# A change to a kernel

A Trainium2 kernel in raw Bass. Each change is traced through the code before it is run; then its result is given, and at the end why.

## The inputs

From the reference program:

~~~python
D_MODEL = 1024
BATCH = 1
SEQ = 256
DEPTH = 2
N_MEM = 256
RMS_EPS = 1e-6
MAX_POS_OFFSET = 1024
MASK_VALUE = -1e30
SSM_GROUPS = 32
SSM_GROUP_CH = 16
SSM_WIDTH = SSM_GROUPS * SSM_GROUP_CH
SSM_STATE = 64
MLA_HEADS = 8
MLA_Q_RANK = 512
MLA_KV_RANK = 256
MLA_NOPE = 64
MLA_ROPE = 32
MLA_V = 64
MLA_WIDTH = MLA_HEADS * MLA_V
ROPE_THETA = 10000.0
Q_BLOCK = 128
HG_HEADS = 4
HG_DK = 128
HG_DV = 128
HG_WIDTH = HG_HEADS * HG_DK
HG_CHUNK = 64
X_HEADS = 4
X_HEAD_DIM = 128
X_WIDTH = X_HEADS * X_HEAD_DIM
D_FF = -(-(8 * D_MODEL) // (3 * 256)) * 256
N_BRANCH = 3
IN_SPLITS = [SSM_WIDTH, MLA_Q_RANK, MLA_KV_RANK, MLA_ROPE,
             HG_HEADS * HG_DK, HG_HEADS * HG_DK, HG_HEADS * HG_DV, HG_HEADS * HG_DV,
             N_BRANCH * D_MODEL]
D_IN = sum(IN_SPLITS)
HEAD_DIM = 64
A_HEADS = 8
A_KV = 1
A_WINDOW = 128
A_QBLOCK = 128
B_HEADS = 8
B_KV = 2
CMP_LEN = 32
CMP_STRIDE = 16
CMP_HIDDEN = 256
SLC_LEN = 64
SLC_TOPN = 8
WIN_LEN = 512
B_QBLOCK = 128
C_HEADS = 16
def setup_inputs(seed=0):
    out = dict(first_inputs(seed))
    for name, value in second_inputs(seed + 1).items():
        if name != "x":
            out[name + "_2"] = value
    return out
def setup_inputs(seed=0):
    import zlib
    import numpy as np
    out = dict(_drawn_inputs(seed))
    spreads = {}
    factors = {'ssm_lam_re': 64.0,
     'ssm_lam_im': 3.712,
     'ssm_b_re': 5.275,
     'ssm_b_im': 5.169,
     'ssm_c_re': 5.256,
     'ssm_c_im': 5.194,
     'ssm_log_step': 3.943,
     'mla_q_norm': 8.0,
     'mla_kv_norm': 4.61,
     'norm_cross': 7.441,
     'norm_mem': 4.862,
     'b_ada_2': 8.0,
     'norm_g_2': 8.0,
     'a_sinks_2': 22.211,
     'cmp_pe_k_2': 8.0,
     'cmp_w1_k_2': 5.437,
     'cmp_w2_k_2': 5.116,
     'cmp_pe_v_2': 8.0,
     'final_g_2': 7.38}
    for name, (base, spread) in spreads.items():
        noise = np.random.default_rng([zlib.crc32(name.encode()), seed]).standard_normal(out[name].shape)
        drawn = base * np.exp(spread * noise) if base else spread * noise
        out[name] = __import__('jax').numpy.asarray(drawn.astype(out[name].dtype))
    for name, factor in factors.items():
        out[name] = (out[name] * factor).astype(out[name].dtype)
    return out
~~~

## The kernel

This version passes the check below. Parts that the changes do not touch are left out, as marked.

~~~python
from contextlib import ExitStack
import itertools
import math
import numpy as np
import concourse.bass as bass
from concourse import mybir
F32 = mybir.dt.float32
I32 = mybir.dt.int32
U8 = mybir.dt.uint8
ALU = mybir.AluOpType
ACT = mybir.ActivationFunctionType
AXX = mybir.AxisListType.X
# ... lines 13 to 79 left out
    at, cols, n = {}, [], 0
    for name, a in parts.items():
        at[name] = (n, n + a.shape[1])
# ... lines 83 to 99 left out
        self.at = {n: first + i for i, n in enumerate(names)}
# ... lines 101 to 129 left out
        self.at = {p[0]: i for i, p in enumerate(pieces)}
# ... lines 131 to 178 left out
class Attention:
    def __init__(self, units, jobs, ojobs, sems, probs, turned, stats, ident, base=0):
        self.u, self.jobs, self.ojobs = units, jobs, ojobs
        self.negmax_ready, self.rows_ready = sems
        self.probs, self.turned, self.stats, self.ident = probs, turned, stats, ident
# ... lines 184 to 188 left out
    def pe(self, nc, pe, i, between):
# ... lines 190 to 198 left out
        if 0 <= i - LAG < len(self.u):
            j = i - LAG
            u = self.u[j]
            b = self.jobs.begin(pe, f"{u['name']} turned")
# ... lines 203 to 209 left out
        if 0 <= i - LAG - 1 < len(self.u):
# ... lines 211 to 216 left out
            self.jobs.evacuated(pe, f"{u['name']} turned")
# ... lines 218 to 220 left out
            for s, v in enumerate(vs):
                n = v.shape[0]
                t0 = P if s and u["keys"][0] <= P else 0
                ins = nc.tensor.matmul(b[:, t0:S], v, self.turned[0:n, j % 2, s, t0:S],
# ... lines 225 to 227 left out
    def act(self, nc, act, i):
        if 0 <= i - LAG < len(self.u):
            j = i - LAG
            u = self.u[j]
            b = self.jobs.full(act, f"{u['name']} turned")
            n = min(P, u["keys"][0])
            ins = nc.scalar.activation(self.turned[0:n, j % 2, 0, :], b[0:n, 0:S], ACT.Copy)
            if u["keys"][1] > P:
                t0 = P if u["keys"][0] <= P else 0
                ins = nc.scalar.activation(self.turned[:, j % 2, 1, t0:S], b[:, S + t0:2 * S], ACT.Copy)
            self.jobs.release(ins, f"{u['name']} turned")
# ... lines 239 to 297 left out
PAIR_LAG = 2
class PairAttention:
    def __init__(self, units, jobs, ojobs, sems, psum, scratch, stats, ident, base=0):
        self.u, self.jobs, self.ojobs, self.psum = units, jobs, ojobs, psum
        self.negmax_ready, self.rows_ready = sems
        self.probs, self.turned = scratch
        self.stats, self.ident, self.base = stats, ident, base
        self.steps = len(units) + PAIR_LAG + 1
# ... lines 306 to 308 left out
    def row(self, i, h, t, n):
        at = 768 * (i % (PAIR_LAG + 1)) + (128 * h if t == 0 else 256 + 256 * h)
        return self.probs[:, at:at + n]
    def column(self, i, s):
        at = 768 * (i % 2) + 512 * s
        return self.turned[:, at:at + (256 if s else 512)].rearrange("p (h t) -> p h t", h=2)
    def banks(self, name):
        b = [self.jobs.at[f"{name} scores {n}"] % WORK_BANKS for n in range(2)]
        if b[1]:
            return [(self.psum[:, b[0]:b[0] + 2, :], slice(0, 2))]
        return [(self.psum[:, b[n]:b[n] + 1, :], slice(n, n + 1)) for n in range(2)]
    def bank(self, name, n):
        return self.jobs.bank(self.jobs.at[f"{name} scores {n}"] % WORK_BANKS)
    def pe(self, nc, pe, i):
        if 0 <= i - PAIR_LAG - 1 < len(self.u):
            self.outputs(nc, pe, i - PAIR_LAG - 1)
        if i < len(self.u):
            self.scores(nc, pe, (i,))
        if 0 <= i - PAIR_LAG < len(self.u):
            self.turn(nc, pe, i - PAIR_LAG)
    def outputs(self, nc, pe, j):
# ... lines 330 to 334 left out
        for s in range(len(vs)):
            self.jobs.evacuated(pe, f"{u['name']} turned {s}")
# ... lines 337 to 351 left out
        for at in range(last + 1):
# ... lines 353 to 361 left out
    def turn(self, nc, pe, j):
        u = self.u[j]
        for s in range(-(-u["keys"][1] // P)):
            b = self.jobs.begin(pe, f"{u['name']} turned {s}")
# ... lines 366 to 375 left out
    def act(self, nc, act, i):
        if 0 <= i - PAIR_LAG < len(self.u):
            self.copies(nc, act, i - PAIR_LAG)
        if i < len(self.u):
            self.exponentials(nc, act, i)
    def copies(self, nc, act, j):
        u = self.u[j]
        for s in range(-(-u["keys"][1] // P)):
            b = self.jobs.full(act, f"{u['name']} turned {s}")
# ... lines 385 to 388 left out
            self.jobs.release(ins, f"{u['name']} turned {s}")
# ... lines 390 to 403 left out
    def dve(self, nc, dve, link, i):
# ... lines 405 to 408 left out
        if 0 <= i - PAIR_LAG - 1 < len(self.u):
            self.stored(nc, dve, i - PAIR_LAG - 1)
# ... lines 411 to 466 left out
def pair_jobs(units, fill=None):
    names = []
    for i in range(len(units) + PAIR_LAG + 1):
        if i < len(units):
            names += [f"{units[i]} scores {n}" for n in range(2)]
        if 0 <= i - PAIR_LAG < len(units):
            u = units[i - PAIR_LAG]
            names += [f"{u} turned {s}" for s in range(1 if u.endswith("cmp") else 2)]
        names += [x for x in (fill or {}).get(i, []) if not x.startswith(("silu", "part"))]
    return names
def tensor_helpers(nc, pe, jobs, ojobs, ring, m):
# ... lines 478 to 487 left out
    def sum_squares_after(name, source, squares, before, summed, nth, outputs, between=None):
# ... lines 489 to 542 left out
    def ada_turned(layer, n):
        b = ojobs.begin(pe, f"ada{layer}{n} turned")
# ... lines 545 to 550 left out
def ada_store(V, dve, link, m, ojobs, layer, n):
    name = f"ada{layer}{n} turned"
# ... lines 553 to 555 left out
    at = ROWS["b_ada"][0] + 4 * n
# ... lines 557 to 574 left out
def attention_jobs(units, fill=None):
    names = []
    for i in range(len(units) + LAG + 1):
# ... lines 578 to 580 left out
        if 0 <= i - LAG < len(units):
            names.append(f"{units[i - LAG]} turned")
# ... lines 583 to 626 left out
def layer_plan(layer, before):
# ... lines 628 to 647 left out
    for _, turned, scored, fill in MLA_VISITS:
        names += [f"{MLA_UNITS[i]} turned {s}" for i in turned for s in range(2)]
# ... lines 650 to 659 left out
def layer_o_plan(layer):
    names = ["square latents", "hg out 0", "hg out 1", "ssm out 0", "ssm out 1"] + [f"mla heads{c}" for c in range(4)]
    names += ["square xc", "mem heads0", "mem heads1", "square xf"]
    return names + [f"ada{l}{n} turned" for l, n in ADA_GAP[layer]]
# ... lines 664 to 722 left out
        at, n = ROWS[name]
# ... lines 724 to 749 left out
def first_block_layer(nc, block, layer, a, m, sems, books):
# ... lines 751 to 755 left out
    sig, next_sig = sems["named"][layer], sems["named"][layer + 1]
# ... lines 757 to 804 left out
    probs, turned = m["probs"], m["turned"]
# ... lines 806 to 809 left out
        at, _ = ROWS[name]
# ... lines 811 to 877 left out
        at = down_half(half, g)
# ... lines 879 to 888 left out
    for c in range(MLA_H // 2):
        def strip(h, width, c=c):
            at = width * ((2 * c + h) % (P // width))
            return slice(at, at + width)
# ... lines 893 to 917 left out
    mem = Attention(mem_units, jobs, ojobs, att_sems, probs, turned, m["stats"], ident,
                    base=layer * UNITS + len(mla_units))
    @block.tensor
    def _(pe):
# ... lines 922 to 983 left out
        for n, part in enumerate(("re", "im")):
            b = jobs.begin(pe, f"bT {part}")
# ... lines 986 to 989 left out
        for n, part in enumerate(("re", "im")):
            b = jobs.begin(pe, f"cT {part}")
# ... lines 992 to 1043 left out
        def level_job(level):
# ... lines 1045 to 1048 left out
            for h in range(HG_H):
# ... lines 1050 to 1056 left out
                else:
                    for t, g in itertools.product(range(TT), range(2)):
                        at = slice(t * P + HALF * g, t * P + HALF * g + HALF)
                        whole = slice(h * S + at.start, h * S + at.stop)
# ... lines 1061 to 1091 left out
        def ssm_in(i):
# ... lines 1093 to 1099 left out
            for c in range(2):
                for n in range(GROUP):
                    at = slice(32 * n, 32 * n + 32)
# ... lines 1103 to 1106 left out
        def ssm_out(i):
# ... lines 1108 to 1110 left out
            for nth, (w, by, part) in enumerate(((0, 0, 0), (2, 1, 1), (1, 1, 0), (1, 0, 1))):
                for n in range(GROUP):
                    at = slice(32 * n, 32 * n + 32)
                    ins = nc.tensor.matmul(ssm_out.bank[at, (i % 2) * S:(i % 2) * S + S], cT[:, w, i, at],
                                           products[(2 * i + n // 2) % 3][by][:, n % 2, part, :],
# ... lines 1116 to 1202 left out
        for outputs, turned, scored, names in MLA_VISITS:
            for i in outputs:
                mla.outputs(nc, pe, i)
            for i in turned:
# ... lines 1207 to 1284 left out
        for part in ADA_GAP[layer]:
            ada_turned(*part)
# ... lines 1287 to 1340 left out
    def _(act):
# ... lines 1342 to 1357 left out
        if layer == 0:
# ... lines 1359 to 1361 left out
            for half in range(2):
                at = slice(half * D // 2, (half + 1) * D // 2)
# ... lines 1364 to 1373 left out
        root(rstd[:, 0:S], "square x", slice(0, S), D).then_inc(sig["root"], 1)
# ... lines 1375 to 1428 left out
        if layer == 0:
            root(rstd[:, S:2 * S], "square mem", slice(0, S), D).then_inc(sig["mem_root"], 1)
        for n in range(2):
            copy(f"hq{n}", hq[:, n * 512:(n + 1) * 512], func=ACT.Silu)
        nc.scalar.activation(c_act, col("c", 0, KT), ACT.Silu).then_inc(sig["c_silu"], 1)
# ... lines 1434 to 1465 left out
        for n in range(len(HG_STEPS)):
# ... lines 1467 to 1477 left out
            if n == 6:
                tables(0)
                root(rstd[:, 0:S], "square latents", slice(0, S), QR, ojobs)
                root(rstd[:, S:2 * S], "square latents", slice(S, 2 * S), KVR, ojobs).then_inc(sig["root"], 1)
                act.wait_ge(sig["units_made"], len(EARLY))
                nc.scalar.activation(hg, hg, ACT.Silu)
# ... lines 1484 to 1492 left out
        for n in range(2):
            root(E[1][:, n * 512:(n + 1) * 512], f"hg square {n}", slice(0, 512), P).then_inc(sig["root"], 1)
# ... lines 1495 to 1517 left out
        for _, turned, scored, _ in MLA_VISITS:
            for i in turned:
# ... lines 1520 to 1552 left out
        root(rstd[:, 0:S], "square xc", slice(0, S), D, ojobs).then_inc(sig["root"], 1)
# ... lines 1554 to 1562 left out
        root(rstd[:, 0:S], "square xf", slice(0, S), D, ojobs).then_inc(sig["root"], 1)
# ... lines 1564 to 1575 left out
        for u in range(FF_STEPS + DOWN_STEPS):
# ... lines 1577 to 1583 left out
            if u < FF_STEPS:
                act.wait_ge(sig["combined"], u + 1)
                nc.scalar.activation(whole[:, 0], whole[:, 0], ACT.Silu).then_inc(sig["gate_silu"], 1)
# ... lines 1587 to 1611 left out
    def _(dve):
# ... lines 1613 to 1671 left out
        refine("square x", 1, [(slice(0, S), rstd[:, 0:S], D)])
# ... lines 1673 to 1708 left out
        def inputs_made():
# ... lines 1710 to 1717 left out
            for c, op in enumerate((ALU.subtract, ALU.add)):
                dst = Bm[c].rearrange("p (j g h) -> p j g h", j=NPAIR, g=2)
                for g in range(2):
                    at = slice(64 * g, 64 * g + 64)
# ... lines 1722 to 1738 left out
        for h in range(HG_H):
            at = slice(h * S, (h + 1) * S)
# ... lines 1741 to 1752 left out
        if layer == 0:
            refine("square mem", 1, [(slice(0, S), rstd[:, S:2 * S], D)], signal="mem_root")
# ... lines 1755 to 1876 left out
        for n in range(len(HG_STEPS)):
# ... lines 1878 to 1918 left out
            if n == 7:
                early_store("hg d")
                refine("square latents", 2, [(slice(0, S), rstd[:, 0:S], QR),
                                             (slice(S, 2 * S), rstd[:, S:2 * S], KVR)], ojobs)
# ... lines 1923 to 1925 left out
        for t, A in enumerate((A0, A1)):
            for g in range(2):
                at = slice(HALF * g, HALF * g + HALF)
# ... lines 1929 to 1931 left out
        def hg_gate():
            for n in range(2):
                at = slice(n * 512, (n + 1) * 512)
                refine(f"hg square {n}", 3 + n, [(slice(0, 512), E[1][:, at], P)])
# ... lines 1936 to 2057 left out
        for _, turned, scored, _ in MLA_VISITS:
# ... lines 2059 to 2131 left out
        def residual(prefix, before=None):
# ... lines 2133 to 2177 left out
        refine("square xc", 5, [(slice(0, S), rstd[:, 0:S], D)], ojobs)
# ... lines 2179 to 2204 left out
        def mix_down(u, which):
            c = u - FF_STEPS
            def quarter(m_, half, g):
                w = ring.arrived(dve, f"down{c}.{g}")
                at = slice(down_half(half, g).start - 8 * g, down_half(half, g).stop - 8 * g)
# ... lines 2210 to 2240 left out
        refine("square xf", 6, [(slice(0, S), rstd[:, 0:S], D)], ojobs)
# ... lines 2242 to 2267 left out
            jobs.evacuated(dve, f"c{u}")
            b = jobs.full(dve, f"d{u}")
            jobs.release(V.tensor_tensor(whole[:, :, 0, 1, :], by_two(four), by_two(b[:, 0:S]), ALU.add), f"d{u}")
            jobs.evacuated(dve, f"d{u}")
            dve.sem_inc(sig["combined"], 1)
            if u + 1 < FF_STEPS:
                mix_ff(u + 1, (3,))
            dve.wait_ge(sig["gate_silu"], u + 1)
            link(V.tensor_tensor(ffT[:, 2 * u:2 * u + 2, :].rearrange("p m (n t) -> p m n t", n=2), whole[:, 0],
                                 whole[:, 1], ALU.mult))
            dve.sem_inc(sig["ff_ready"], 1)
            if u in (4, 8):
                mix_down_tokens(u // 4 - 1, range(4))
            if u == 9:
                mix_down_tokens(2, (0,))
            if u < 2:
                ada_store(V, dve, link, m, ojobs, *ADA_GAP[layer][u])
        mix_down_tokens(2, (1, 2, 3))
        for u in range(FF_STEPS, FF_STEPS + DOWN_STEPS):
            mix_down(u, (3,))
            c = 2 * (u - FF_STEPS)
            x = [[xT[:, c + m_, n * P:(n + 1) * P] for n in range(2)] for m_ in range(2)]
            def add(to, what):
                return V.tensor_tensor(to, to, what, ALU.add)
            dve.wait_ge(sig["parts_copied"], UNITS_AHEAD + u + 1)
            b = jobs.full(dve, f"a{u}")
            link(add(x[0][0], one[:, 0:P]))
            jobs.release(add(x[0][0], b[:, S:S + P]), f"a{u}")
            b = jobs.full(dve, f"b{u}")
            link(V.tensor_tensor(two[:, 0:P], one[:, 0:P], b[:, 0:P], ALU.add))
            jobs.release(V.tensor_tensor(four[:, 0:P], two[:, 0:P], b[:, S:S + P], ALU.add), f"b{u}")
            if u + 1 < FF_STEPS + DOWN_STEPS:
                mix_down(u + 1, (0, 1))
            jobs.evacuated(dve, f"b{u}")
            add(x[0][1], four[:, 0:P])
            link(add(x[1][1], four[:, 0:P]))
            link(add(x[1][0], two[:, 0:P]))
            b = jobs.full(dve, f"c{u}")
            add(x[1][1], b[:, 0:P])
            link(add(x[1][0], b[:, 0:P]))
            jobs.release(add(x[1][0], b[:, S:S + P]), f"c{u}")
            if u + 1 < FF_STEPS + DOWN_STEPS:
                mix_down(u + 1, (2,))
            if u == FF_STEPS + 1:
                if layer == 0:
                    params("next params", m["par"][1], next_sig["par_ready"])
                    norm_memory(later_mem, 1, next_sig["mem_normed"])
                else:
                    b = jobs.full(dve, "next params")
                    jobs.release(V.tensor_copy(m["par2"][:, 0:NROWS2], b[:, 0:NROWS2]), "next params")
                    jobs.evacuated(dve, "next params")
                    dve.sem_inc(next_sig["par_ready"], 1)
            if u == FF_STEPS + DOWN_STEPS - 1:
                add_squares(V, dve, link, next_sig["squares"], next_sig["summed"], lambda c: hT[:, 2 * c:2 * c + 2, :], 0)
                if layer:
                    add_squares(V, dve, link, next_sig["gained"], next_sig["gained_summed"], m["gained_pair"], 0)
            b = jobs.full(dve, f"d{u}")
            jobs.release(add(x[0][1], b[:, 0:P]), f"d{u}")
            for job in "acd":
                jobs.evacuated(dve, f"{job}{u}")
            dve.sem_inc(sig["down_added"], 1)
A_UNITS = [f"a{c}" for c in range(4)]
B_UNITS = [f"b{c} {branch}" for c in range(4) for branch in ("slc", "win", "cmp")]
# ... lines 2331 to 2339 stand in the diff
          8: ["part 0", "part 1"], 9: ["part 2"]}
SEVENS = ["V0", "Z0", "V1", "Z1"]
# ... lines 2342 to 2348 stand in the diff
SECOND_O += [f"ada1{n} turned" for n in (4, 5)] + [f"c heads{c}" for c in range(8)] + ["square 3"]
EVEN_TILES = [slice(2 * c, 2 * c + 2) for c in range(4)]
ODD_TILES = EVEN_TILES[0:3] + [slice(6, 7), slice(7, 8)]
ROWS2 = {}
for _name, _n in (("nfinal", 8), ("ng0", 8), ("ng1", 8), ("final", 8), ("pe_k", 16), ("pe_v", 16)):
    ROWS2[_name] = (sum(n for _, n in ROWS2.values()), _n)
NROWS2 = sum(n for _, n in ROWS2.values())
def second_plan():
    names = ["ada04", "square 0", "square 1", "ada05", "ada10", "qa0", "qa1", "ka"]
    names += ["kw", "va", "vw"] + pair_jobs(AB_UNITS, AB_FILL)
    names += [f"even out{c}" for c in range(4)]
    names += ["ada14", "ada15", ] + ODD_FIRST
    names += pair_jobs(C_UNITS, C_FILL)
    names += [f"odd out{c}" for c in range(5)] + [f"final{n}" for n in range(4)]
    return names
def second_pieces(a):
    out = []
    def piece(key, w, k0, kt, c0, cols, last, of=0):
        source = [w[of, k0 * P:(k0 + kt) * P, c0:c0 + cols].rearrange("(k p) n -> p k n", p=P)]
        out.append((key, source, kt, cols, last, 1))
    def wide(key, w, c0, cols, last, of=0):
        for h in range(2):
            piece(f"{key}.{h}", w, 4 * h, 4, c0, cols, last, of)
    def ada(layer, n):
        wide(f"ada{layer}{n}", a["w_ada_2"], 512 * n, 512, f"ada{layer}{n}", layer)
    for part in ADA_FIRST:
        ada(*part)
    w = a["w_in_even_2"]
    wide("qa", w, E_QA, 512, "qa1")
    wide("kva", w, E_KA, 128, "ka")
    wide("kvwg", w, E_KW, 280, "vw")
    wide("kvcs", w, E_KC, 512, "vs")
    wide("qb", w, E_QB, 512, "qb1")
    for x in "vk":
        for n in range(2):
            piece(f"w1{x}.{n}", a[f"cmp_w1_{x}_2"], 8 * n, 8, 0, CMP_H, f"hidden {x}")
    wide("zb", w, E_ZB, 512, "zb3")
    wide("za", w, E_ZA, 512, "za3")
    for n in (1, 2, 3):
        ada(1, n)
    for n in range(2):
        wide(f"even out{n}", a["w_out_even_2"], 512 * n, 512, f"even out{2 * n + 1}")
    for n in (4, 5):
        ada(1, n)
    w = a["w_in_odd_2"]
    def seven(key, w, c0):
        for h in range(2):
            piece(f"{key}.{h}", w, 4 * h, 4, c0, 512, f"{key.upper()} {'cd'[h]}")
    wide("q0", w, 0, 512, "q1")
    wide("k0", w, 1024, 512, "k1")
    seven("v0", w, 2048)
    seven("z0", w, 3072)
    wide("q1", w, 512, 512, "q3")
    wide("k1", w, 1536, 512, "k3")
    seven("v1", w, 2560)
    seven("z1", w, 3584)
    for n in range(2):
        wide(f"odd out{n}", a["w_out_odd_2"], 512 * n, 512, f"odd out{(1, 4)[n]}")
    return out
NPARAM2 = len(ROWS2)
def load_second_params(eng, a, m, param_in):
    rows = m["rows2"]
    def param(dst, src):
        eng.dma_start(dst, src).then_inc(param_in, 16)
    def row(name, src):
        at, n = ROWS2[name]
# ... lines 2415 to 2422 left out
def second_block(nc, block, a, m, sems, books, out):
# ... lines 2424 to 2427 left out
    sig = sems["named"][DEPTH]
# ... lines 2429 to 2433 left out
    probs, turned = m["probs"], m["turned"]
# ... lines 2435 to 2460 left out
    hidden = [G[:, 5552 + 256 * i:5808 + 256 * i] for i in range(2)]
# ... lines 2462 to 2467 left out
        at, _ = ROWS2[name]
# ... lines 2469 to 2477 left out
    c_out = G[:, 2048:3584].rearrange("p (k t) -> p k t", t=S)
# ... lines 2479 to 2484 left out
    def unit(name, c, q, k, masks, v, out_, store, keys=(P, S), **more):
        half = (slice(0, 64), slice(64, P))
# ... lines 2487 to 2507 left out
    for c in range(4):
        g = c // 2
        for i, (k, v) in enumerate(((kS[:, g, :], [vS[:, s, g, :] for s in range(TT)]),
# ... lines 2511 to 2515 left out
            b_units.append(unit(B_UNITS[3 * c + i], c, qb, k, masks, v, (f"b heads{c}", i == 0, i == 2), stored(4, c),
                                gate=lambda h, c=c, i=i: gl[:, :, 3 * (2 * c + h) + (i + 1) % 3],
                                wait=roped(3 + g, *(("k cmp",) if i == 2 else ())),
                                v_wait=copied(("vs", "vw", "v cmp")[i]), **more))
    c_units = [unit(C_UNITS[c], c, qO, kO[:, c, :], causal, [vO[:, s, c * P:(c + 1) * P] for s in range(TT)],
                    (f"c heads{c}", True, True), raw_store(c_out, c) if c in RAW else stored(0, c),
# ... lines 2522 to 2530 left out
    def _(sp):
        parts = halves_moved["x"] + halves_moved["mem"]
        for n in (1, 3):
            jobs.evacuated(sp, f"final{n}")
            at = slice(256 * (n - 1), 256 * (n - 1) + 512)
# ... lines 2536 to 2539 left out
    def _(pe):
# ... lines 2541 to 2551 left out
        for part in ADA_FIRST[0:2]:
            ada_turned(*part)
# ... lines 2554 to 2565 left out
        def hidden_layer(n, x):
            b = jobs.begin(pe, f"hidden {x}")
# ... lines 2568 to 2574 left out
        def hidden_turned(n, x):
            b = jobs.begin(pe, f"hidden {x} turned")
            jobs.evacuated(pe, f"hidden {x}")
            for half in range(2):
                ins = nc.tensor.matmul(b[:, 32 * half:32 * half + 32], hidden[n][:, half * P:(half + 1) * P],
                                       const("strips")[:, 0:32], start=True, stop=True)
            close(ins)
        def k_cmp():
            b = jobs.begin(pe, "k cmp")
            pe.wait_ge(sig["small_in"], 16 * 5)
            jobs.evacuated(pe, "hidden k turned")
# ... lines 2586 to 2589 left out
        def v_cmp():
            b = jobs.begin(pe, "v cmp")
            jobs.evacuated(pe, "hidden v turned")
# ... lines 2593 to 2612 left out
        def even_tile(k):
            pe.wait_ge(sig["gated"], 1) if k < 4 else ojobs.evacuated(pe, f"b heads{k - 4}")
        def odd_tile(k):
            if k in RAW:
                pe.wait_ge(sig["gated"], 3 if k >= 4 else 2)
            else:
                ojobs.evacuated(pe, f"c heads{k}")
        def ab_fill(i):
            for name in AB_FILL.get(i, []):
                n = int(name[-1]) if name[-1].isdigit() else None
                if name.startswith("silu"):
# ... lines 2624 to 2626 left out
                elif name.startswith("part ada"):
                    ada_turned(1, int(name[9]))
                elif name.startswith("part"):
# ... lines 2630 to 2638 left out
                elif name in ("hidden k", "hidden v"):
                    hidden_layer("kv".index(name[-1]), name[-1])
                elif name.startswith("hidden"):
                    hidden_turned("kv".index(name[7]), name[7])
                elif name == "k cmp":
                    k_cmp()
                elif name == "v cmp":
# ... lines 2646 to 2654 left out
        def last_output(prefix, name, before, nth, between=None):
# ... lines 2656 to 2704 left out
        for i in range(att_c.steps):
            att_c.pe(nc, pe, i)
            for name in C_FILL.get(i, []):
                if name.startswith("part"):
                    out_part("odd", int(name[-1]), range(4), odd_tile)
                elif not name.startswith("silu"):
# ... lines 2711 to 2735 left out
    def _(act):
# ... lines 2737 to 2745 left out
            r = TURNS.index(of)
            if r >= len(turn) and job == of:
                act.wait_ge(sig["turns_used"], r - len(turn) + 1)
            b = jobs.full(act, job)[:, 0:tiles * S].rearrange("p (n t) -> p n t", t=S)
            for at in range(0, rows_, 64):
                nc.scalar.activation(turn[r % len(turn)][at:at + 32, n:n + tiles, :], b[at + 32:at + 64], ACT.Copy,
                                     scale=-scale)
                nc.scalar.activation(turn[r % len(turn)][at + 32:at + 64, n:n + tiles, :], b[at:at + 32], ACT.Copy,
                                     scale=scale)
        def warm():
            link(approximate_root(nc, m["warm"], m["eps"], 1, m["eps"]))
        def square(n):
            warm()
            for c, tiles in enumerate(EVEN_TILES if n == 2 else ODD_TILES):
                jobs.evacuated(act, f"{'even' if n == 2 else 'odd'} out{c}")
                nc.scalar.activation(sq[:, tiles, :], xT[:, tiles, :], ACT.Square).then_inc(sig["squares"], 1)
            b = ojobs.full(act, f"square {n}")
            root, sums = (rstd[:, 0:S], b[:, 0:S]) if n == 2 else (token_rstd, b[:, 0:TT])
            approximate_root(nc, root, sums, D, m["eps"]).then_inc(sig["root"], 1)
        def ada_copy(layer, n, slot_before=None):
            if slot_before:
                ojobs.full(act, f"ada{slot_before} turned")
            copy(f"ada{layer}{n}", m["ada_rows"][(6 * layer + n) % ADA_SLOTS])
        def shifted(layer):
            for k in range(KT):
                act.wait_ge(sig["scaled"], KT * layer + k + 1)
                nc.scalar.activation(hT[:, k, :], hT[:, k, :], ACT.Identity,
                                     bias=ada[:, 24 * layer + k:24 * layer + k + 1]).then_inc(sig["normed"], 1)
        b = jobs.full(act, "square 0")
        approximate_root(nc, rstd[:, 0:S], b[:, 0:S], D, m["eps"]).then_inc(sig["root"], 1)
        ada_copy(*ADA_FIRST[0])
        act.wait_ge(sig["second_sum"], 1)
        approximate_root(nc, rstd[:, S:2 * S], second_sum, D, m["eps"]).then_inc(sig["root"], 1)
        ada_copy(*ADA_FIRST[1])
        shifted(0)
        ada_copy(*ADA_FIRST[2])
        for n in range(2):
            turned_pairs(f"qa{n}", f"qa{n}", scale=scale)
            copy(f"qa{n}", qa[:, 2 * n:2 * n + 2, :], scale=scale)
        turned_pairs("ka", "ka", tiles=1, rows_=64)
        b = jobs.full(act, "ka")
        nc.scalar.activation(raw[0:64, 3, :], b[0:64, 0:S], ACT.Copy)
        jobs.release(nc.scalar.activation(va_turned[64:P, :], b[64:P, 0:S], ACT.Copy), "ka")
        turned_pairs("kw", "kw", tiles=1)
        copy("kw", raw[:, 2, :], 0, S)
        b = jobs.full(act, "va").rearrange("p (t n) -> p t n", t=TT)[:, :, 0:64]
        nc.scalar.activation(vA[:, :, 0:64], b, ACT.Copy)
        jobs.release(nc.scalar.activation(vA[:, :, 64:P], b, ACT.Copy), "va")
        def copy_values(name, dst):
            b = jobs.full(act, name).rearrange("p (t n) -> p t n", t=TT)
            for t in range(TT):
                for half in range(2):
                    ins = nc.scalar.activation(dst[:, t, :, 64 * half:64 * half + 64],
                                               b[:, t, 0:P].rearrange("p (g n) -> p g n", g=2), ACT.Copy)
            if name == "vw":
                ins = nc.scalar.activation(gl, b[:, :, P:P + 24], ACT.Sigmoid)
            jobs.release(ins, name)
        copy_values("vw", vW)
        def silu(x):
            at, names = SILU[x]
            if isinstance(names, str):
                act.wait_ge(sig["seven_made"], SEVENS.index(names) + 1)
# ... lines 2808 to 2814 stand in the diff
                if name.startswith("part"):
                    continue
                if name.startswith("silu"):
                    silu(name[-1])
                elif name.startswith("ada"):
                    n = int(name[4])
                    ada_copy(1, n, {1: None, 2: None, 3: "04"}[n])
                elif name == "kvc":
                    turned_pairs("kvc", "kvc", tiles=1)
                    copy("kvc", raw[:, 0, :], 0, S, last=False)
                    copy("kvc", vc, S, S)
                elif name == "ks":
                    turned_pairs("ks", "kvc", 1, tiles=1)
                    copy("ks", raw[:, 1, :], 0, S)
                elif name == "vs":
                    copy_values("vs", vS)
                elif name.startswith("qb"):
                    turned_pairs(name, name, scale=scale)
                    copy(name, qb[:, 2 * n:2 * n + 2, :], scale=scale)
                elif name in ("hidden k", "hidden v"):
                    copy(name, hidden["kv".index(name[-1])], 0, CMP_H)
                elif name.startswith("hidden"):
                    b = jobs.full(act, name)[:, 0:64].rearrange("p (h n) -> p h n", h=2)[:, :, 0:30]
                    jobs.release(nc.scalar.activation(hid["kv".index(name[7])], b, ACT.Gelu_apprx_tanh), name)
                elif name == "k cmp":
                    copy(name, kC, 0, 30)
                elif name == "v cmp":
                    copy(name, vC, 0, 2 * P, CMP_N)
                else:
                    copy(name, z[:, n + (4 if name[1] == "b" else 0), :], 0, S)
        for i in range(att_ab.steps):
            att_ab.act(nc, act, i)
            ab_fill(i)
        square(2)
        ada_copy(1, 4, "05")
        ada_copy(1, 5, "10")
        shifted(1)
        def odd_copy(name):
            if name[0].isupper():
                key, job = name.split()
                u = SEVENS.index(key)
                if job == "a":
                    b = jobs.full(act, name)
                    if u:
                        jobs.evacuated(act, f"{SEVENS[u - 1]} b")
                    nc.scalar.activation(one, b[:, 0:S], ACT.Copy).then_inc(sig["parts_copied"], 1)
                return
            n = int(name[-1])
            turned_pairs(name, name, scale=scale if name[0] == "q" else 1.0)
            if name[0] == "q":
                copy(name, qO[:, 2 * n:2 * n + 2, :], scale=scale)
            else:
                copy(name, kO[:, 2 * n:2 * n + 2, :])
        for name in ODD_FIRST:
            odd_copy(name)
        for i in range(att_c.steps):
            att_c.act(nc, act, i)
            for name in C_FILL.get(i, []):
                if name.startswith("silu"):
                    silu(name[-1])
                elif not name.startswith("part"):
                    odd_copy(name)
# ... lines 2877 to 2880 left out
        for n in (0, 2):
            jobs.evacuated(act, f"final{n}")
            at = slice(256 * n, 256 * n + 512)
            act.dma_start(out[0, 0:P, at], o_nat[:, 0, at]).then_inc(halves_moved["x" if n == 0 else "mem"][0], 16)
    @block.vector
    def _(dve):
# ... lines 2887 to 2910 left out
        def residual(prefix, layer, before, all_tiles, after=None):
# ... lines 2912 to 2921 left out
                    after(c)
            jobs.evacuated(dve, f"{prefix}{len(all_tiles) - 1}")
        refined(0, jobs)
        r2 = m["newton"][:, 0:S]
        link(V.tensor_tensor(r2, rstd[:, 0:S], rstd[:, 0:S], ALU.mult))
        b = jobs.full(dve, "square 1")
        jobs.release(V.tensor_tensor(second_sum, b[:, 0:S], r2, ALU.mult), "square 1")
        jobs.evacuated(dve, "square 1")
        dve.sem_inc(sig["second_sum"], 1)
        dve.wait_ge(sig["root"], 2)
        link(refine_root(V, link, second_sum, rstd[:, S:2 * S], r2, D))
        link(V.tensor_tensor(r2, rstd[:, 0:S], rstd[:, S:2 * S], ALU.mult))
        modulated(r2, both)
        scaled(lambda k: col("nfinal", k), xT, sig["x_normed"], rstd[:, 0:S])
        def rope(name, x, rows_=P):
            n, sw = x.shape[1], turn[TURNS.index(name) % len(turn)]
            jobs.evacuated(dve, "ks" if name == "kvc" else name)
            cs, sn = (const(c)[0:rows_].unsqueeze(1).broadcast_to([rows_, n, S]) for c in ("cos2", "sin2"))
            V.tensor_tensor(x, x, cs, ALU.mult)
            link(V.tensor_tensor(sw[0:rows_, 0:n, :], sw[0:rows_, 0:n, :], sn, ALU.mult))
            link(V.tensor_tensor(x, x, sw[0:rows_, 0:n, :], ALU.add))
            dve.sem_inc(sig["turns_used"], 1)
        def both_halves(dst, src):
            for half in range(2):
                at = slice(64 * half, 64 * half + 64)
                for g in range(2):
                    ins = V.tensor_copy(dst[at, g, :], src[64 * g:64 * g + 64, :])
            link(ins)
        def roped():
            dve.sem_inc(sig["rope_done"], 1)
        def windows(n):
            jobs.evacuated(dve, "kvc")
            src = (raw[:, 0, :], vc)[n]
            for g in range(2):
                V.tensor_copy(KK[n][0:64, g, :], src[64 * g:64 * g + 64, :])
                ins = V.tensor_copy(KK[n][64:P, g, 0:S - 1], src[64 * g:64 * g + 64, 1:S])
            link(V.memset(KK[n][64:P, :, S - 1:S], 0.0))
            v = KK[n].rearrange("p g (c m two) -> p m g c two", m=8, two=2)
            V.memset(U[n][:, :, 2 * CMP_N:32], 0.0)
            for mh in range(2):
                pe_ = col("pe_k" if n == 0 else "pe_v", 8 * mh, 8).unsqueeze(2).unsqueeze(3)
                to = U[n][:, 8 * mh:8 * mh + 8, 0:2 * CMP_N].rearrange("p m (g c) -> p m g c", g=2)
                ins = V.tensor_tensor(to, v[:, :, :, mh:mh + CMP_N, 0],
                                      pe_.broadcast_to([P, 8, 2, CMP_N]), ALU.add)
            ins.then_inc(sig["windows"], 1)
        def gated(dst, src, silus, *stores):
            for name in stores:
                ojobs.evacuated(dve, name)
            dve.wait_ge(sig["silu"], silus)
            V.tensor_tensor(dst, dst, src, ALU.mult).then_inc(sig["gated"], 1)
        for c in range(2):
            rope(f"qa{c}", qa[:, 2 * c:2 * c + 2, :])
        rope("ka", raw[0:64, 3:4, :], 64)
        for half in range(2):
            ins = V.tensor_copy(kA[64 * half:64 * half + 64, :], raw[0:64, 3, :])
        link(ins)
        roped()
        dve.wait_ge(sig["small_in"], 16 * 5)
        link(V.tensor_scalar(minus_sinks, sinks, -1.0, None, ALU.mult))
        for part in ADA_FIRST:
            ada_store(V, dve, link, m, ojobs, *part)
        rope("kw", raw[:, 2:3, :])
        both_halves(kW, raw[:, 2, :])
# ... lines 2985 to 2990 stand in the diff
            if i == 2:
                rope("kvc", raw[:, 0:2, :])
                windows(0)
                both_halves(kS, raw[:, 1, :])
                jobs.evacuated(dve, "vw")
                roped()
            if i in (3, 8):
                c = (3, 8).index(i)
                rope(f"qb{c}", qb[:, 2 * c:2 * c + 2, :])
# ... lines 3000 to 3006 stand in the diff
            if i == 18:
                ada_store(V, dve, link, m, ojobs, 1, 3)
                gains(1)
        dve.wait_ge(sig["x_normed"], KT)
        residual("even out", 0, 4, EVEN_TILES)
        def mix_weights(u, which):
            if u == len(SEVENS):
                return
            key = SEVENS[u].lower()
            split = "p k (m g n) -> p k g m n" if key[0] == "v" else "p k (g m n) -> p k g m n"
            w = [ring.arrived(dve, f"{key}.{h}").rearrange(split, g=2, m=2) for h in range(2)]
            q = [[w[half][:, :, :, m_, :] for half in range(2)] for m_ in range(2)]
            for i in which:
                x, y, op = ((q[1][0], q[1][1], ALU.add), (sums[0], q[0][0], ALU.subtract),
                            (q[0][0], q[1][0], ALU.subtract), (q[0][1], sums[1], ALU.subtract))[i]
                link(V.tensor_tensor(sums[i], x, y, op))
                dve.sem_inc(sig["weights_mixed"], 1)
        def mix_tokens():
            t = [[hT[:, 4 * half:4 * half + 4, n * P:(n + 1) * P] for n in range(2)] for half in range(2)]
            dve.wait_ge(sig["normed"], 2 * KT)
            for i, (x, y) in enumerate(((t[0][1], t[0][0]), (t[1][1], mixed[0]), (t[1][1], t[0][1]),
                                        (t[1][0], mixed[1]))):
                link(V.tensor_tensor(mixed[i], x, y, ALU.subtract))
                dve.sem_inc(sig["tokens_mixed"], 1)
        def by_two(x):
            return x.rearrange("p (g t) -> p g t", g=2)
        def seven_store(name):
            key, job = name.split()
            u, h = SEVENS.index(key), int(key[1])
            if key[0] == "V":
                def to(m_, n):
                    return by_two(vO[:, n, 512 * h + 256 * m_:512 * h + 256 * m_ + 256])
            else:
                whole = {"Q": qO, "K": kO, "Z": z}[key[0]][:, 4 * h:4 * h + 4, :]
                def to(m_, n):
                    return whole.rearrange("p (g m) (n t) -> p g m n t", m=2, n=2)[:, :, m_, n, :]
            b = jobs.full(dve, name)
            first, second = b[:, 0:S], b[:, S:2 * S]
            if job == "a":
                dve.wait_ge(sig["parts_copied"], u + 1)
                jobs.release(V.tensor_tensor(to(0, 0), by_two(one), by_two(second), ALU.add), name)
            elif job == "b":
                link(V.tensor_tensor(two, one, first, ALU.add))
                jobs.release(V.tensor_tensor(four, two, second, ALU.add), name)
                mix_weights(u + 1, (0, 1))
                jobs.evacuated(dve, name)
            elif job == "c":
                V.tensor_tensor(to(1, 1), by_two(four), by_two(first), ALU.add)
                link(V.tensor_tensor(three, two, first, ALU.add))
                jobs.release(V.tensor_tensor(to(1, 0), by_two(three), by_two(second), ALU.add), name)
                mix_weights(u + 1, (2,))
            else:
                jobs.release(V.tensor_tensor(to(0, 1), by_two(four), by_two(first), ALU.add), name)
                for x in "acd":
                    jobs.evacuated(dve, f"{key} {x}")
                dve.sem_inc(sig["seven_made"], 1)
                mix_weights(u + 1, (3,))
        refined(2, ojobs)
        modulated(rstd[:, 0:S], gs[:, 8:16])
        mix_tokens()
        mix_weights(0, range(4))
        rope("q0", qO[:, 0:2, :])
        rope("k0", kO[:, 0:2, :])
        roped()
        for name in ODD_FIRST:
            if name[0].isupper():
                seven_store(name)
        for n in (4, 5):
# ... lines 3075 to 3086 stand in the diff
            for name in C_FILL.get(i, []):
# ... lines 3088 to 3096 stand in the diff
        ojobs.release(refine_root(V, link, b[:, 0:TT], token_rstd, token_scratch, D), "square 3")
        ojobs.evacuated(dve, "square 3")
        dve.sem_inc(sig["token_rstd"], 1)
        for n in (1, 3):
            b = jobs.full(dve, f"final{n}")
            jobs.release(V.tensor_scalar(o_nat[:, 1, 256 * (n - 1):256 * (n - 1) + 512], b, token_rstd[:, 1:2], None,
                                         ALU.mult), f"final{n}")
def load_weights(nc, block, a, m, sems, ring):
    first, second = sems["named"][0], sems["named"][DEPTH]
    half_const = CONST_AT["ones"][1]
    @block.sync
    def _(sp):
        def put(dst, src, signal):
            sp.dma_start(dst, src).then_inc(signal, 16)
        def input_in(name, dst):
            for half in range(2):
                at = slice(half * D // 2, (half + 1) * D // 2)
                put(dst[:, :, at], a[name][0, :, at].rearrange("(t p) n -> p t n", p=P),
                    sems["shared"]["halves_moved"][name][half])
        def masks_in():
            ring.landed_first(sp)
            put(m["const_tile"][:, half_const:], a["c_const"][:, half_const:], first["tables_in"])
        def tables_in():
            load_raw(sp, 0, a, m, first["raw_in"])
            put(m["vm"][:, :, :].rearrange("p t n -> p (t n)")[:, 0:HALF * len(LEVELS)], a["c_levels"],
                first["tables_in"])
            put(m["kv"][:, 0, :].bitcast(I32), a["positions"][0].partition_broadcast(P), first["tables_in"])
            load_second_params(sp, a, m, second["rows_in"])
        def next_layer():
            sp.wait_ge(first["hg_gated"], 1)
            load_rows(sp, 1, a, m, sems["named"][1]["rows_in"])
            load_raw(sp, 1, a, m, sems["named"][1]["raw_in"])
        def small_params():
            put(m["sinks"], a["a_sinks_2"][0].partition_broadcast(P), second["small_in"])
            for n, x in enumerate("kv"):
                for half in range(2):
                    put(m["w2"][n][:, :, 64 * half:64 * half + 64],
                        a[f"cmp_w2_{x}_2"][0].rearrange("(h p) n -> p h n", p=P), second["small_in"])
        put(m["const_tile"][:, 0:half_const], a["c_const"][:, 0:half_const], first["ident_in"])
        input_in("x", m["QK"][:, 0:2048].rearrange("p (t n) -> p t n", t=TT))
        load_rows(sp, 0, a, m, first["rows_in"])
        summed = {f"{layer} down{c}.{g}": (sems["named"][layer]["weights_mixed"],
                                                4 * (UNITS_AHEAD + FF_STEPS + c + 1))
                  for layer in range(DEPTH) for c in range(DOWN_STEPS) for g in range(3)}
        ring.load(sp, {"0 hq.0": masks_in, "0 kv.0": tables_in, "0 glu gate.0": next_layer, "2 qb.0": small_params},
                  FIRST_PIECES, summed)
def build(nc, a, out):
    with ExitStack() as ctx:
        def sb(name, shape, dt=F32):
            return ctx.enter_context(nc.sbuf_tensor(name, shape, dt))
        def sem(name):
            return ctx.enter_context(nc.semaphore(name))
        m = {}
        m["const_tile"] = sb("const", [P, NCONST])[:, :]
        m["levels"] = sb("levels", [P, HALF * len(LEVELS)], U8)[:, :]
        m["reset"] = sb("reset", [P, 4 * (CHUNK + 1)])[:, :]
        m["const"] = lambda name: m["const_tile"][:, CONST_AT[name][0]:CONST_AT[name][1]]
        m["ring"] = sb("ring", [P, RING, 2048])
        for name in ("xT", "hT", "memT"):
            m[name] = sb(name, [P, KT, S])[:, :, :]
        m["G"] = sb("G", [P, 6176])
        m["QK"] = sb("QK", [P, 4096])
        m["SCR"] = sb("SCR", [P, 5120])
# ... lines 3160 to 3177 left out
        m["pair_scratch"] = (m["SCR"][:, 2560:2560 + 768 * (PAIR_LAG + 1)], m["SCR"][:, 512:2048])
        m["probs"] = m["SCR"][:, 2048:2048 + 512 * PROBS].rearrange("p (r t k) -> p r t k", r=PROBS, t=TT)
        m["turned"] = m["SCR"][:, 512:1536].rearrange("p (r s t) -> p r s t", r=2, s=TT)
# ... lines 3181 to 3214 left out
        books, pieces, before, o_before = [], [], 0, 0
# ... lines 3216 to 3231 left out
    out, before = [], 0
# ... lines 3233 to 3259 left out
~~~

## The check

Each version is built for the chip and then run in the instruction-level simulator with its race detector on. The run must end, and the outputs must be finite and agree with the reference within bounds. A version can fail by a data race, a semaphore race, a deadlock, NaN or inf, wrong values, a read of memory that it has not written, or a refusal by the build. The simulator fills memory that was never written with NaN and refuses most reads of bytes that still belong to an earlier tile. The race detector takes semaphore waits and drains, with what follows from them, as order. Queue order serves between TensorE's matmuls and transposes, except in the row-tile case below; on another engine it does not order a compute instruction's write after an earlier compute instruction's read, whatever the distance. It also counts as data races, when nothing orders them, two engines on one PSUM bank and 32-partition quadrant, reads included; two matmuls from different row tiles of one tiling mode into one bank and quadrant; and two Pool instructions in which different Q7 cores both read or both write the same 16 partitions, the cores being counted from each operand's start partition. A wait on an engine's compute instruction covers its earlier compute instructions. Most reads of SBUF or PSUM bytes last written under another tensor's name are refused, padding included.

## Change 1, to the kernel above

~~~diff
--- before.py
+++ after.py
@@ -2331,9 +2331,9 @@
 AB_UNITS = A_UNITS + B_UNITS
 C_UNITS = [f"c{c}" for c in range(8)]
 AB_FILL = {0: ["kvc"], 1: ["ks"], 2: ["vs", "qb0"], 3: ["qb1", "hidden v", "hidden k"],
-           4: ["zb0", "hidden v turned", "hidden k turned"], 5: ["zb1", "k cmp", "v cmp"], 6: ["zb2"],
-           7: ["zb3", "silu b"], 8: ["za0"], 9: ["za1"], 10: ["ada11"], 11: ["za2"], 12: ["part ada11", "ada12"],
-           13: ["za3", "silu a"], 14: ["ada13"], 15: ["part ada12"], 16: ["part 0"], 17: ["part 1"],
+           4: ["zb0", "hidden v turned", "hidden k turned"], 5: ["zb1", "k cmp", "v cmp"], 6: ["za0"],
+           7: ["za1", "silu b"], 8: ["za2"], 9: ["za3"], 10: ["ada11", "silu a"], 11: ["zb2"],
+           12: ["part ada11", "ada12"], 13: ["zb3"], 14: ["ada13"], 15: ["part ada12", "silu e"], 16: ["part 0"], 17: ["part 1"],
            18: ["part ada13", "part 2"]}
 C_FILL = {0: ["q1", "k1"], 1: ["Z0 a", "Z0 b"], 2: ["q2", "k2"], 3: ["Z0 c", "Z0 d", "silu c"], 4: ["q3", "k3"],
           5: ["V1 a", "V1 b"], 6: ["V1 c", "V1 d", "Z1 a"], 7: ["Z1 b", "Z1 c", "Z1 d", "silu d"],
@@ -2342,7 +2342,8 @@
 RAW = {0: 0, 4: 4, 5: 5}
 ODD_FIRST = ["q0", "k0", "V0 a", "V0 b", "V0 c", "V0 d"]
 TURNS = ["qa0", "qa1", "ka", "kw", "kvc", "qb0", "qb1"] + [f"{x}{n}" for n in range(4) for x in "qk"]
-SILU = {"a": (0, ["za0", "za1", "za2", "za3"]), "b": (4, ["zb0", "zb1", "zb2", "zb3"]), "c": (0, "Z0"), "d": (4, "Z1")}
+SILU = {"a": (slice(0, 4), ["za0", "za1", "za2", "za3"]), "b": (slice(4, 6), ["zb0", "zb1"]),
+        "e": (slice(6, 8), ["zb2", "zb3"]), "c": (slice(0, 4), "Z0"), "d": (slice(4, 8), "Z1")}
 ADA_FIRST = [(0, 4), (0, 5), (1, 0)]
 SECOND_O = [f"ada{l}{n} turned" for l, n in ADA_FIRST] + [f"a heads{c}" for c in range(4)]
 SECOND_O += ["b heads0", "b heads1", "ada11 turned", "b heads2", "ada12 turned", "b heads3", "ada13 turned", "square 2"]
@@ -2808,7 +2809,7 @@
             else:
                 for name in names:
                     jobs.evacuated(act, name)
-            nc.scalar.activation(z[:, at:at + 4, :], z[:, at:at + 4, :], ACT.Silu).then_inc(sig["silu"], 1)
+            nc.scalar.activation(z[:, at, :], z[:, at, :], ACT.Silu).then_inc(sig["silu"], 1)
         def ab_fill(i):
             for name in AB_FILL.get(i, []):
                 n = int(name[-1]) if name[-1].isdigit() else None
@@ -2985,6 +2986,8 @@
         for i in range(att_ab.steps):
             if i == 6 + PAIR_LAG + 1:
                 dve.wait_ge(sig["silu"], 1)
+            if i == 12 + PAIR_LAG + 1:
+                dve.wait_ge(sig["silu"], 3)
             att_ab.dve(nc, dve, link, i)
             if i == 1:
                 windows(1)
@@ -3000,7 +3003,7 @@
                 roped()
             if i == 13:
                 ada_store(V, dve, link, m, ojobs, 1, 1)
-            if i == 14:
+            if i == 13:
                 gated(z[:, 0:4, :], a_out, 2, *(f"a heads{c}" for c in range(4)))
             if i == 16:
                 ada_store(V, dve, link, m, ojobs, 1, 2)
@@ -3075,12 +3078,12 @@
             ada_store(V, dve, link, m, ojobs, 1, n)
         for i in range(att_c.steps):
             if i == 1 + PAIR_LAG + 1:
-                dve.wait_ge(sig["silu"], 3)
+                dve.wait_ge(sig["silu"], 4)
             if i == 6 + PAIR_LAG + 1:
-                dve.wait_ge(sig["silu"], 4)
+                dve.wait_ge(sig["silu"], 5)
             att_c.dve(nc, dve, link, i)
-            if i in (1, 3, 5):
-                n = (i + 1) // 2
+            if i in (0, 2, 4):
+                n = i // 2 + 1
                 rope(f"q{n}", qO[:, 2 * n:2 * n + 2, :])
                 rope(f"k{n}", kO[:, 2 * n:2 * n + 2, :])
                 roped()
@@ -3088,9 +3091,9 @@
                 if name[0].isupper():
                     seven_store(name)
             if i == 5:
-                gated(z[:, 0, :], c_out[:, 0, :], 3, "c heads0")
+                gated(z[:, 0, :], c_out[:, 0, :], 4, "c heads0")
             if i == 8:
-                gated(z[:, 4:6, :], c_out[:, 4:6, :], 4, "c heads4", "c heads5")
+                gated(z[:, 4:6, :], c_out[:, 4:6, :], 5, "c heads4", "c heads5")
         residual("odd out", 1, 8, ODD_TILES, final_gains)
         b = ojobs.full(dve, "square 3")
         dve.wait_ge(sig["root"], 4)
~~~

### Trace

1. The hunks in order.
 - `AB_FILL`: za0..za3 move to steps 6, 7, 8 and 9, and zb2/zb3 to 11 and 13. "silu a" moves from 13 to 10, "silu b" stays at 7, and a new "silu e" is at 15. This changes the order of PSUM jobs and ACT copies into `z`.
 - `SILU`: the first entry becomes a slice. "b" covers z tiles 4:6 and "e" covers 6:8.
 - `silu(x)`: indexes `z[:, at, :]` and still increments `sig["silu"]` by 1.
 - DVE AB loop: new wait `silu >= 3` at i = 12 + PAIR_LAG + 1 = 15, before `att_ab.dve`.
 - `gated` over `z[:, 0:4, :]`: moves from i = 14 to i = 13, still needing silu 2.
 - DVE C loop: waits 3→4 and 4→5. Ropes move from i = 1, 3, 5 to 0, 2, 4. Gated thresholds become 4 and 5.

2. Fill lists. `second_plan` and the PE and ACT fills all read the same `AB_FILL`, so job order stays common to them. `pair_jobs` filters names starting with "silu" and "part", so "silu e" makes no job. On ACT, `name.startswith("silu")` calls `silu("e")` through `name[-1]`. Destination indices come from `n + (4 if name[1] == "b" else 0)`: za0..3 go to 0..3 and zb2, zb3 to 6, 7, as the slices expect.

3. Slices. The old `at:at + 4` over 0 and 4 equals `slice(0, 4)` and `slice(4, 8)` for "c" and "d". "b" waits for zb0, zb1 (steps 4, 5) before step 7. "a" waits for za0..za3 (6 to 9) before step 10. "e" waits for zb2 (11) and zb3 (13) before step 15. Each read is of written bytes, with ordinary fp32 ACT operands in SBUF.

4. Semaphore values in ACT's order: b gives 1, a gives 2, e gives 3, c gives 4, d gives 5. The new thresholds 3, 4 and 5 name the right events, and all increments come from ACT.

5. Unit positions. `AB_UNITS` holds a0..a3 at 0..3, then b{c} slc, win, cmp at 4+3c, 5+3c, 6+3c. That is 16 units, so `steps` = 16 + 2 + 1 = 19. Storing lags by 3: b0 cmp (6) at i = 9, b1 cmp (9) at 12, b2 cmp (12) at 15, b3 cmp (15) at 18. `stored(4, c)` names gate tile 4 + c, so b0 and b1 use "silu b", and b2 is the first to need "silu e". The threshold at i = 15 is therefore placed for the right data.

6. Question: can ACT reach "silu e" while DVE sits at that wait? ACT's loop is `att_ab.act(nc, act, i)` and then `ab_fill(i)`. At i = 15, `act` does `copies(13)` and, since 15 < 16, `exponentials(15)`. Only then does `ab_fill(15)` skip "part ada12" and run `silu("e")`. So silu 3 follows the exponentials of unit 15 in ACT's stream.

7. What do the exponentials of unit 15 need? Their body is left out, but the class takes `self.negmax_ready, self.rows_ready = sems`; an exponential with a row maximum needs that unit's negated maximum. The scores sit in PSUM, which GpSimd cannot touch, and the row reduction along the free dimension belongs to the Vector engine by the Trainium skill's GPSIMD engine selection table. The producer is then `PairAttention.dve`, whose first lines (405 to 408) are left out.

8. Could `dve(i)` compute the maximum of unit i + 1, so that `dve(14)` already covers unit 15? Unit 4 (b0 slc) has `wait=roped(3 + g)` with g = 0, that is 3. In the AB part, DVE's `roped()` calls are one after "ka", one in the i == 2 block, and one in the `if i in (3, 8)` block. The third comes after `att_ab.dve(3)`. If `dve(3)` needed the scores of unit 4, the passing code would already wait in a circle. So the maximum of unit 4 is taken in step 4 or later. The C loop agrees: the ropes for q1/k1, units 2 and 3, followed `att_c.dve(1)` in the old code. Nothing special-cases unit 15 in the printed lines, so its maximum comes in `dve(15)` at the earliest.

9. At i = 15, then: DVE executes `dve.wait_ge(sig["silu"], 3)` ahead of `att_ab.dve(..., 15)`. The value is 2. ACT is in `att_ab.act(15)`, waiting for the maximum of unit 15, which DVE issues only past its wait. Neither advances, and the circle does not depend on timing.

10. The older waits have room. "silu b" at step 7 serves i = 9, the old "silu a" at 13 served i = 14, "silu c" at 3 serves i = 4, and "silu d" at 7 serves `gated` at i = 8 and the wait at i = 9. Each release stands at least one ACT step earlier; only "silu e" shares the step of its waiter.

11. `gated` at i = 13: silu 2 comes from ACT step 10, and units 0 to 3 store at i = 3 to 6. It runs after `att_ab.dve(13)`, and closes.

12. C ropes: `rope("q1")` at i = 0 follows `att_c.dve(0)`. PE issues q1 and k1 in fill 0 and ACT copies them after `act(0)`, whose maximum DVE has already issued. The same holds at 2 and 4. No circle appears here.

13. Weighing: indices, values and written bytes hold up. The DVE wait for 3 at i = 15 against ACT's increment after the exponentials of unit 15 forms a cycle. It rests on the left-out body making maxima on DVE, which the names and the rope order support. The forecast is a deadlock in the AB loop at step 15.

Verdict before the run: it deadlocks (chance of passing: 7 in 100).

### Result

The version deadlocked.

~~~text
DeadlockException: Deadlock detected!
simulate(): machine quiescent with 13 timeline(s) still parked — deadlock:
  Core 0: ACT waits for DVE, DVE waits for ACT.
  Core 0: ACT is stuck at I-13999 (Activation, kernel.py:400): negmax_ready (Sem121) is 31 and must be >= 32. DVE I-14637 (TensorScalarPtr, kernel.py:435) would add 1, but comes 5 instructions after I-14630, where DVE is stuck; 8 more instructions would add to it.
  Core 0: DVE is stuck at I-14630 (EventSemaphore, just before kernel.py:417): silu_2 (Sem252) is 2 and must be >= 3. ACT I-14005 (Activation, kernel.py:2812) would add 1, but comes 6 instructions after I-13999, where ACT is stuck; 2 more instructions would add to it.
  Core 0: PL is stuck at I-15128 (EventSemaphore, just after kernel.py:1610): barrier_Pool_Activation_PE_DVE_SP_gather (Sem96) is 0 and must be >= 4. ACT I-15119 (Drain, just after kernel.py:2885) would add 1, but comes 162 instructions after I-13999, where ACT is stuck; 3 more instructions would add to it.
  Core 0: PE is stuck at I-12761 (EventSemaphore, just before kernel.py:342): out_bank_free0 (Sem106) is 20 and must be >=
~~~

## Trying a fix

Steps 6 to 9 found it. ACT's I-13999 sees `negmax_ready` at 31 of 32, DVE's I-14630 sees `silu_2` at 2 of 3; their increments, I-14637 and I-14005, each follow the other wait. "silu e" must precede the exponentials of unit 15. The PE line is cut.

~~~diff
--- before.py
+++ after.py
@@ -2334,5 +2334,5 @@
            4: ["zb0", "hidden v turned", "hidden k turned"], 5: ["zb1", "k cmp", "v cmp"], 6: ["za0"],
            7: ["za1", "silu b"], 8: ["za2"], 9: ["za3"], 10: ["ada11", "silu a"], 11: ["zb2"],
-           12: ["part ada11", "ada12"], 13: ["zb3"], 14: ["ada13"], 15: ["part ada12", "silu e"], 16: ["part 0"], 17: ["part 1"],
+           12: ["part ada11", "ada12"], 13: ["zb3"], 14: ["ada13", "silu e"], 15: ["part ada12"], 16: ["part 0"], 17: ["part 1"],
            18: ["part ada13", "part 2"]}
 C_FILL = {0: ["q1", "k1"], 1: ["Z0 a", "Z0 b"], 2: ["q2", "k2"], 3: ["Z0 c", "Z0 d", "silu c"], 4: ["q3", "k3"],
~~~

At fill 14, "silu e" follows only the exponentials of unit 14, whose maximum DVE issues before its wait at 15. It also follows the zb3 copy of fill 13 and the ada13 copy, which ACT had passed in the failing run. No PSUM job moves and the silu order stays b, a, e. The risk left is a second fault in the part not yet run, chiefly the earlier C ropes; their printed waits close, so a pass is likely. Chance of passing: 85 in 100.

The patched version passed the check.

The patched version passed; it was not run on a chip. The circle at step 15 is cured: "silu e" ends in ACT step 14, with the wait and its threshold kept. "Must precede" holds while the wait for 3 stands ahead of `att_ab.dve` at 15. The change keeps every part; only this Silu runs one step earlier. The earlier C ropes passed with the rest, but no run tested them alone.

## Why change 1 failed

The deciding rule, in the code and the message, is that an engine cannot pass its own wait to issue what the other engine needs. Before the change zb0 to zb3 all lay in "silu b", in ACT's step 7, and DVE awaited it at i = 9, so the increment never depended on a maximum behind the wait. A chip would hang too: the Trainium skill's hang guide names unsatisfiable semaphore waits as a cause.

The trace in hindsight. Step 9 decided it, resting on steps 6, 7 and 8. With the deciding bodies left out, 7 and 8 inferred from the names and the rope order that DVE makes the maximum of unit 15 no earlier than `dve(15)`; the message settles that. Step 10's comparison also holds, and it points at the repair: the patched version gives "silu e" one step of room, and the other waits have at least that. The runs showed no second fault, and the earlier `gated` of step 11 and the earlier C ropes of step 12 pass as they stand.

To carry over. When a wait is added to one engine's step loop, find the step at which the other engine increments, and check that this increment does not follow work needing something the waiting engine issues only after that wait, in the same step or a later one.
